# A change to a kernel

A Trainium2 kernel in Tile. Each change is traced through the code before it is run; then its result is given, and at the end why.

## The inputs

From the reference program:

~~~python
D_MODEL = 1024
BATCH = 1
SEQ = 512
DEPTH = 2
HEAD_DIM = 64
D_MIX = D_MODEL
N_HEADS_A = 4
N_HEADS_B = 4
N_HEADS_C = D_MIX // HEAD_DIM - N_HEADS_A - N_HEADS_B
ROPE_DIM = HEAD_DIM // 4
ROPE_THETA = 500000.0
MOBA_BLOCK = 256
MOBA_TOPK = 3
DSA_TOPK = 256
IDX_HEADS = 8
IDX_DIM = 64
Q_BLOCK = 128
D_FF = 2816
N_MOD = 9
RMS_EPS = 1e-6
NEG = -1e30
kernel_name = "hymba_style_moba_dsa_stickbreaking_macaron"
SPLIT_SIZES = (N_HEADS_A * HEAD_DIM, N_HEADS_A * HEAD_DIM, N_HEADS_A * HEAD_DIM,
               N_HEADS_B * HEAD_DIM, N_HEADS_B * HEAD_DIM, N_HEADS_B * HEAD_DIM,
               IDX_HEADS * IDX_DIM, IDX_DIM, IDX_HEADS,
               N_HEADS_C * HEAD_DIM, N_HEADS_C * HEAD_DIM, N_HEADS_C * HEAD_DIM)
D_IN = sum(SPLIT_SIZES)
_drawn_inputs = setup_inputs
def setup_inputs(seed: int = 0) -> dict:
    key = jax.random.key(seed)
    ks = jax.random.split(key, 12)
    f32 = jnp.float32
    x = jax.random.normal(ks[0], (BATCH, SEQ, D_MODEL), f32)
    c = jax.random.normal(ks[1], (BATCH, D_MODEL), f32)
    w_ada = jax.random.normal(ks[2], (DEPTH, D_MODEL, N_MOD * D_MODEL), f32) * D_MODEL ** -0.5
    b_ada = 0.01 * jax.random.normal(ks[3], (DEPTH, N_MOD * D_MODEL), f32)
    norm_g = 1.0 + 0.02 * jax.random.normal(ks[4], (DEPTH, 3, D_MODEL), f32)
    w_in = jax.random.normal(ks[5], (DEPTH, D_MODEL, D_IN), f32) * D_MODEL ** -0.5
    qk_g = 1.0 + 0.02 * jax.random.normal(ks[6], (DEPTH, 4, HEAD_DIM), f32)
    out_g = 1.0 + 0.02 * jax.random.normal(ks[7], (DEPTH, D_MIX), f32)
    w_out = jax.random.normal(ks[8], (DEPTH, D_MIX, D_MODEL), f32) * D_MIX ** -0.5
    ffn_w1 = jax.random.normal(ks[9], (DEPTH, 2, D_MODEL, D_FF), f32) * D_MODEL ** -0.5
    ffn_w3 = jax.random.normal(ks[10], (DEPTH, 2, D_MODEL, D_FF), f32) * D_MODEL ** -0.5
    ffn_w2 = jax.random.normal(ks[11], (DEPTH, 2, D_FF, D_MODEL), f32) * D_FF ** -0.5
    return {"x": x, "c": c, "w_ada": w_ada, "b_ada": b_ada, "norm_g": norm_g, "w_in": w_in,
            "qk_g": qk_g, "out_g": out_g, "w_out": w_out, "ffn_w1": ffn_w1,
            "ffn_w3": ffn_w3, "ffn_w2": ffn_w2}
def setup_inputs(seed=0):
    import zlib
    import numpy as np
    out = dict(_drawn_inputs(seed))
    spreads = {}
    factors = {'b_ada': 2.696, 'norm_g': 2.812, 'qk_g': 8.0, 'out_g': 3.873}
    for name, (base, spread) in spreads.items():
        noise = np.random.default_rng([zlib.crc32(name.encode()), seed]).standard_normal(out[name].shape)
        drawn = base * np.exp(spread * noise) if base else spread * noise
        out[name] = __import__('jax').numpy.asarray(drawn.astype(out[name].dtype))
    for name, factor in factors.items():
        out[name] = (out[name] * factor).astype(out[name].dtype)
    return out
~~~

## The kernel

This version passes the check below. Lines that stand in the diff are not repeated here, as marked.

~~~python
from contextlib import ExitStack
import numpy as np
import concourse.bass as bass
import concourse.tile as tile
from concourse import mybir
F32 = mybir.dt.float32
F32R = mybir.dt.float32r
I32 = mybir.dt.int32
AF = mybir.ActivationFunctionType
# ... lines 10 to 16 stand in the diff
D = 1024
KC = D // P
FF = 2816
NF = FF // P
HALF = NF // 2
DEPTH = 2
NMOD = 9
HD = 64
RD = 16
EPS = 1e-6
NEG = -1e30
TAKEN = -3e38
TOPK = 128
# ... lines 30 to 39 stand in the diff
        for fc in range(hf * HALF, (hf + 1) * HALF):
            for w in ("ffn_w1", "ffn_w3"):
                yield [(w, (l, f), k, ((fc * P, (fc + 1) * P),)) for k in range(KC)]
        flat = [("ffn_w2", (l, f), k, ((m * P, (m + 1) * P),))
                for m in range(KC) for k in range(hf * HALF, (hf + 1) * HALF)]
        for i in range(0, len(flat), 8):
            yield flat[i:i + 8]
def cols_blocks(l, ranges):
    n = sum(b - a for a, b in ranges)
    per = 1024 // n
    for k in range(0, KC, per):
        yield [("w_in", (l,), kk, ranges) for kk in range(k, min(k + per, KC))]
MIX_GROUPS = {
    "qi0": ((QI, QI + 256),),
    "qi1": ((QI + 256, QI + 512),),
    "kiv": ((KI, KI + 72), (VC, VC + 256)),
    "vc": ((VC + 256, VC + 512),),
    "va": ((VA, VA + 256),),
    "vb": ((VB, VB + 256),),
}
for _j in range(2):
    MIX_GROUPS["qka%d" % _j] = ((QA + _j * P, QA + (_j + 1) * P), (KA + _j * P, KA + (_j + 1) * P))
    MIX_GROUPS["qkb%d" % _j] = ((QB + _j * P, QB + (_j + 1) * P), (KB + _j * P, KB + (_j + 1) * P))
for _j in range(4):
    MIX_GROUPS["qc%d" % _j] = ((QC + _j * P, QC + (_j + 1) * P),)
    MIX_GROUPS["kc%d" % _j] = ((KCC + _j * P, KCC + (_j + 1) * P),)
MIX_ORDER = ["kiv", "qi0", "qi1", "qc0", "kc0", "qc1", "kc1", "qc2", "kc2", "vc", "qc3", "kc3",
             "qka0", "va", "qka1", "qkb0", "vb", "qkb1"]
# ... lines 68 to 74 stand in the diff
    for l in range(DEPTH):
        out += list(ffn_blocks(l, 0))
        out += list(mix_blocks(l))
        out += list(ffn_blocks(l, 1))
    return out
PIECES = weight_pieces()
class Net:
    def __init__(self, tc, ctx, io):
        self.tc, self.nc, self.ctx, self.io = tc, tc.nc, ctx, io
        self.n = 0
        self.cp = ctx.enter_context(tc.tile_pool(name="consts", bufs=1))
# ... lines 86 to 92 stand in the diff
    def name(self, s):
        self.n += 1
        return "%s_%d" % (s, self.n)
    def t(self, pool, tag, shape, dt=F32, bufs=1):
        return pool.tile(shape, dt, tag=tag, name=self.name(tag), bufs=bufs)
    def setup(self):
# ... lines 99 to 106 stand in the diff
        self.qkg = ld("qkg", [P, DEPTH, 4, HD], io["qk_g"])
        self.rope = ld("rope", [P, 2, NT, RD], io["rope"])
# ... lines 109 to 121 stand in the diff
        self.piece += 1
        blocks = PIECES[self.piece]
        n = sum(sum(b - a for a, b in blk[3]) for blk in blocks)
        raw = self.t(self.wp, "raw", [P, 1024], bufs=3)
        nc.sync.dma_start(raw[:, :n], self.io["w"][self.piece, :, :n])
        hi = self.t(self.wp, "whi", [P, 1024], F32R, bufs=4)
        lo = self.t(self.wp, "wlo", [P, 1024], F32R, bufs=4)
        nc.scalar.copy(hi[:, :n], raw[:, :n])
        nc.vector.tensor_sub(lo[:, :n], raw[:, :n], hi.bitcast(F32)[:, :n])
        c = 0
        for blk in blocks:
            w = sum(b - a for a, b in blk[3])
            self.queue.append((blk, hi[:, c:c + w], lo[:, c:c + w]))
            c += w
    def weight(self, *key):
        if not self.queue:
            self.load_piece()
        blk, hi, lo = self.queue.pop(0)
        assert blk == key, (blk, key)
        return hi, lo
    def mm3(self, out, l, r, start, stop, **kw):
        mm = self.nc.tensor.matmul
        mm(out, l[0], r[0], start=start, stop=False, **kw)
        mm(out, l[0], r[1], start=False, stop=False, **kw)
        mm(out, l[1], r[0], start=False, stop=stop, **kw)
    def rsqrt(self, ss, shape, inv):
        nc = self.nc
        mk = lambda tag: self.t(self.sp, "%s%d" % (tag, int(np.prod(shape[1:]))), shape, bufs=2)
        v, y, u = mk("rv"), mk("ry"), mk("ru")
        nc.vector.tensor_scalar(v, ss, inv, EPS, op0=ALU.mult, op1=ALU.add)
        nc.vector.tensor_scalar(y.bitcast(I32), v.bitcast(I32), -0.5, float(0x5F3759DF),
                                op0=ALU.mult, op1=ALU.add)
        for _ in range(3):
            nc.vector.tensor_mul(u, y, y)
            nc.vector.scalar_tensor_tensor(u, u, -0.5, v, op0=ALU.mult, op1=ALU.mult)
            nc.vector.scalar_tensor_tensor(y, u, 1.5, y, op0=ALU.add, op1=ALU.mult)
        return y
    def ada(self, l, v):
        nc, fp = self.nc, self.fp
        acc = self.t(fp, "adacc", [P, D], bufs=1)
        for k in range(KC):
            if k == KC // 2:
                yield
            w = self.t(fp, "adaw", [P, D], bufs=3)
            nc.sync.dma_start(w, self.io["w_ada"][l, k * P:(k + 1) * P, v * D:(v + 1) * D])
            s = self.silc[:, k:k + 1]
            if k == 0:
                nc.vector.tensor_scalar(acc, w, s, None, op0=ALU.mult)
            else:
                nc.vector.scalar_tensor_tensor(acc, w, s, acc, op0=ALU.mult, op1=ALU.add)
        m = self.cp.tile([P, KC], F32, name="mod_%d_%d" % (l, v))
        for b in range(2):
            ps = self.t(self.ps, "b", [P, 4, P], bufs=8)
            for i in range(4):
                j = 4 * b + i
                nc.tensor.transpose(ps[:, i, :], acc[:, j * P:(j + 1) * P], self.ident)
            nc.vector.tensor_reduce(m[:, 4 * b:4 * b + 4], ps, axis=AX.X, op=ALU.add)
        nc.vector.tensor_add(m, m, self.bada[:, l, v, :])
        kind = v % 3
        if kind == 1:
            nc.vector.scalar_tensor_tensor(m, m, 1.0, self.normg[:, l * 3 + v // 3, :],
                                           op0=ALU.add, op1=ALU.mult)
        elif v in (2, 8):
            nc.vector.tensor_scalar(m, m, 0.5, None, op0=ALU.mult)
        self.mod[l, v] = m
        yield
    def ada_all(self, items):
        for l, v in items:
            yield from self.ada(l, v)
    def norm_begin(self):
        self.nacc = self.t(self.fp, "nacc", [P, S], bufs=1)
    def norm_add(self, m):
        nc = self.nc
        if m == 0:
            nc.scalar.activation(self.nacc, self.x[m], AF.Square)
        else:
            sq = self.t(self.fp, "nsq", [P, S], bufs=2)
            nc.scalar.activation(sq, self.x[m], AF.Square)
            nc.vector.tensor_add(self.nacc, self.nacc, sq)
    def norm_end(self, l, i):
        nc = self.nc
        ss = self.t(self.ps, "b", [P, NT, 2], bufs=8)
        for t in range(NT):
            nc.tensor.matmul(ss[:, t, :], self.nacc[:, t * P:(t + 1) * P], self.ones2,
                             start=True, stop=True)
# ... lines 207 to 214 stand in the diff
            tt = self.t(self.fp, "nt", [P, S], bufs=2)
            nc.vector.scalar_tensor_tensor(tt, self.x[k], a[:, k:k + 1], bc,
                                           op0=ALU.mult, op1=ALU.mult)
            hi = self.t(self.hp, "hh", [P, S], F32R, bufs=8)
            lo = self.t(self.hp, "hl", [P, S], F32R, bufs=8)
            nc.scalar.activation(hi, tt, AF.Identity, bias=b[:, k:k + 1])
            nc.vector.scalar_tensor_tensor(lo, tt, b[:, k:k + 1], hi.bitcast(F32),
                                           op0=ALU.add, op1=ALU.subtract)
            self.h.append((hi, lo))
    def ffn(self, l, f, filler):
        nc = self.nc
        for hf in range(2):
            g = []
            for fc in range(hf * HALF, (hf + 1) * HALF):
                pp = []
                for w in ("ffn_w1", "ffn_w3"):
                    ps = self.t(self.ps, "b", [P, S], bufs=8)
                    for k in range(KC):
                        wt = self.weight(w, (l, f), k, ((fc * P, (fc + 1) * P),))
                        self.mm3(ps, wt, self.h[k], k == 0, k == KC - 1)
                    pp.append(ps)
                sl = self.t(self.fp, "sil", [P, S], bufs=2)
                nc.scalar.activation(sl, pp[0], AF.Silu)
                gf = self.t(self.fp, "gf", [P, S], bufs=2)
                nc.vector.tensor_mul(gf, sl, pp[1])
                hi = self.t(self.fp, "gh", [P, S], F32R, bufs=HALF + 3)
                lo = self.t(self.fp, "gl", [P, S], F32R, bufs=HALF + 3)
                nc.scalar.copy(hi, gf)
                nc.vector.tensor_sub(lo, gf, hi.bitcast(F32))
                g.append((hi, lo))
                next(filler, None)
            gate = self.mod[l, 2 if f == 0 else 8]
            if hf == 1:
                self.norm_begin()
            for m in range(KC):
                ps = self.t(self.ps, "b", [P, S], bufs=8)
                for j in range(HALF):
                    wt = self.weight("ffn_w2", (l, f), hf * HALF + j, ((m * P, (m + 1) * P),))
                    self.mm3(ps, wt, g[j], j == 0, j == HALF - 1)
                nc.vector.scalar_tensor_tensor(self.x[m], ps, gate[:, m:m + 1], self.x[m],
                                               op0=ALU.mult, op1=ALU.add)
                if hf == 1:
                    yield m
    def open_ffn(self, es):
# ... lines 259 to 266 stand in the diff
        ws = [self.weight("w_in", (l,), k, rng) for k in range(KC)]
        for t in tiles:
            ps = self.t(self.pb, "b", [P, S], bufs=2)
            tok = slice(t * P, (t + 1) * P)
            for k in range(KC):
                hk = (self.h[k][0][:, tok], self.h[k][1][:, tok])
                self.mm3(ps[:, :n], hk, ws[k], k == 0, k == KC - 1)
            evac(t, ps)
    def proj_feat(self, l, grp):
        rng = MIX_GROUPS[grp]
        ps = self.t(self.pb, "b", [P, S], bufs=2)
# ... lines 278 to 291 stand in the diff
        ts = slice(tiles[0], tiles[-1] + 1)
        half = RD // 2
        bc = lambda i, s: self.rope[:, i, ts, None, s].to_broadcast([P, n, heads, s.stop - s.start])
        a = self.t(self.mp, "rl", [P, n, heads, RD], bufs=2)
        b = self.t(self.mp, "rl", [P, n, heads, RD], bufs=2)
        nc.vector.tensor_mul(a, x[:, :, :, 0:RD], bc(0, slice(0, RD)))
        nc.vector.tensor_mul(b[:, :, :, 0:half], x[:, :, :, half:RD], bc(1, slice(0, half)))
        nc.vector.tensor_mul(b[:, :, :, half:RD], x[:, :, :, 0:half], bc(1, slice(half, RD)))
        nc.vector.tensor_add(x[:, :, :, 0:RD], a, b)
    def to_feat(self, src, tiles):
        ps = self.t(self.pb, "b", [P, S], bufs=2)
        for t in tiles:
            self.nc.tensor.transpose(ps[:, t * P:(t + 1) * P], src(t), self.ident)
        lo = tiles[0] * P
        nc = self.nc
        hi_t = self.t(self.mp, "qk", [P, S], F32R, bufs=10)
        lo_t = self.t(self.mp, "qk", [P, S], F32R, bufs=10)
        nc.scalar.copy(hi_t[:, lo:], ps[:, lo:])
# ... lines 310 to 420 stand in the diff
            nc.scalar.copy(ki[:, t, 0, :], ps[:, 0:HD])
            nc.scalar.copy(self.wi[:, t, :], ps[:, HD:HD + NIH])
            for i, j in enumerate((4, 5)):
                c = HD + NIH + i * P
                self.put_v(self.v[j], t, ps[:, c:c + P])
        self.proj_tok(l, "kiv", range(NT), evac)
        self.do_rope(ki[:, :, 0:1, :], 1, list(range(NT)))
        nc.vector.tensor_copy(ki[:, :, 1, :], ki[:, :, 0, :])
        yield
        yield self.to_feat(lambda t: ki[:, t, :, :].rearrange("p a b -> p (a b)"), range(NT))
    def index_q(self, l, g):
        nc = self.nc
        tiles = range(1, NT)
        raw = self.t(self.mp, "tok", [P, NT, 256], bufs=2)
        self.proj_tok(l, "qi%d" % g, tiles, lambda t, ps: nc.scalar.copy(raw[:, t, :], ps[:, :256]))
# ... lines 436 to 461 stand in the diff
        for _ in range(TOPK // 8):
            m8 = self.t(self.sp, "m8", [P, 8], bufs=2)
            nc.vector.max(m8, sc)
            nc.vector.match_replace(sc, m8, sc, TAKEN)
        nc.vector.tensor_scalar(sc, sc, TAKEN / 2, NEG, op0=ALU.is_gt, op1=ALU.mult)
    def gains(self, l, gi):
        nc = self.nc
        g = self.t(self.mp, "gq", [P, 2, 2, HD], bufs=1)
        src = lambda i: self.qkg[:, l, gi + i, None, :].to_broadcast([P, 2, HD])
        nc.gpsimd.tensor_scalar(g[:, 0], src(0), HD ** -0.5, None, op0=ALU.mult)
        nc.gpsimd.tensor_copy(g[:, 1], src(1))
        return g.rearrange("p a h d -> p (a h) d")
    def qk_ab(self, l, grp, gains):
        nc, mp = self.nc, self.mp
        raw = self.t(mp, "tok", [P, NT, 256], bufs=2)
        ss = self.t(mp, "qss", [P, NT, 4], bufs=2)
        def evac(t, ps):
            nc.scalar.copy(raw[:, t, :], ps[:, :256])
            sq = self.t(mp, "rl", [P, 256], bufs=2)
            nc.scalar.activation(sq, ps[:, :256], AF.Square)
            nc.vector.tensor_reduce(ss[:, t, :], sq.rearrange("p (h d) -> p h d", d=HD),
                                    axis=AX.X, op=ALU.add)
        self.proj_tok(l, grp, range(NT), evac)
        y = self.rsqrt(ss, [P, NT, 4], 1.0 / HD)
        for t in range(NT):
            r3 = raw[:, t, :].rearrange("p (h d) -> p h d", d=HD)
            nc.vector.tensor_mul(r3, r3, y[:, t, :, None].to_broadcast([P, 4, HD]))
            nc.vector.tensor_mul(r3, r3, gains)
        self.do_rope(raw.rearrange("p t (h d) -> p t h d", d=HD), 4, list(range(NT)))
        yield
        yield [self.to_feat(lambda t: raw[:, t, j * P:(j + 1) * P], range(NT)) for j in range(2)]
    def qk_c(self, l, j):
        nc = self.nc
        ps = self.proj_feat(l, "qc%d" % j)
        q = [self.t(self.mp, "qk", [P, S], F32R, bufs=10) for _ in range(2)]
        nc.scalar.activation(q[0], ps, AF.Copy, scale=HD ** -0.5)
        nc.vector.scalar_tensor_tensor(q[1], ps, HD ** -0.5, q[0].bitcast(F32),
                                       op0=ALU.mult, op1=ALU.subtract)
        return q, self.split(self.proj_feat(l, "kc%d" % j), "qk", S, 10)
    def v_pairs(self, l, grp, chunks):
        vs = {j: self.new_v() for j in chunks}
        self.proj_tok(l, grp, range(NT), lambda t, ps: [
            self.put_v(vs[j], t, ps[:, i * P:(i + 1) * P]) for i, j in enumerate(chunks)])
        self.v.update(vs)
    def mix(self, l):
        nc, tc = self.nc, self.tc
        self.o, self.score = {}, {}
        causal = lambda t: self.causal[:, S - P * (t + 1):]
        sparse = lambda t: causal(t) if t == 0 else self.score[t]
        with ExitStack() as es:
            self.mp = es.enter_context(tc.tile_pool(name=self.name("mp"), bufs=1))
            self.p3 = es.enter_context(tc.tile_pool(name=self.name("p3"), bufs=1, space=PSUM))
# ... lines 514 to 519 stand in the diff
            g0 = self.index_q(l, 0)
            next(g0)
            kf = next(gk)
            g1 = self.index_q(l, 1)
            next(g1)
# ... lines 525 to 603 stand in the diff
            self.norm_add(m)
        for _ in self.ada_all([(0, 0), (0, 1)]):
            pass
        self.norm_end(0, 0)
        for l in range(DEPTH):
            fill = self.ada_all([(0, v) for v in range(2, NMOD)] if l == 0 else [(1, 8)])
# ... lines 610 to 625 stand in the diff
            fill = self.ada_all([] if last else [(1, v) for v in range(NMOD - 1)])
            for m in self.ffn(l, 1, fill):
                if last:
                    nc.scalar.dma_start(io["out"][:, m, :], self.x[m])
                else:
                    self.norm_add(m)
            if not last:
                self.norm_end(l + 1, 0)
        es.close()
        assert self.piece == len(PIECES) - 1 and not self.queue
def constants():
    pos = np.arange(S, dtype=np.float32)
    inv = (np.float32(500000.0) ** (-np.arange(0, RD, 2, dtype=np.float32) / np.float32(RD))).astype(np.float32)
    ang = pos[:, None] * inv[None, :]
    cos, sin = np.cos(ang).astype(np.float32), np.sin(ang).astype(np.float32)
    rope = np.stack([np.concatenate([cos, cos], 1), np.concatenate([-sin, sin], 1)])
    rope = np.ascontiguousarray(rope.reshape(2, NT, P, RD).transpose(2, 0, 1, 3))
    m = np.zeros((P, 6, P), np.float32)
    i = np.arange(P)
    m[:, 0] = np.eye(P)
    m[:, 1] = np.where(i[:, None] >= i[None, :], -1.0, 0.0)
    m[:, 2] = -1.0
    m[:, 3] = np.where(i[:, None] >= i[None, :], NEG, 0.0)
    m[:, 4] = np.where(i[None, :] > i[:, None], NEG, 0.0)
    m[:, 5, 0:2] = 1.0
    m[:64, 5, 2] = 1.0
    m[64:, 5, 3] = 1.0
    return {"rope": rope, "cmat": m}
def lay_out(x, c, w_ada, b_ada, norm_g, w_in, qk_g, out_g, w_out, ffn_w1, ffn_w3, ffn_w2):
    src = {"w_in": w_in, "w_out": w_out, "ffn_w1": ffn_w1, "ffn_w3": ffn_w3, "ffn_w2": ffn_w2}
    w = np.zeros((len(PIECES), P, 1024), np.float32)
    for i, blocks in enumerate(PIECES):
        o = 0
        for name, idx, k, ranges in blocks:
            a = src[name][idx]
            for c0, c1 in ranges:
                w[i, :, o:o + c1 - c0] = a[k * P:(k + 1) * P, c0:c1]
                o += c1 - c0
    feat = lambda a: np.ascontiguousarray(
        np.moveaxis(a.reshape(*a.shape[:-1], -1, P), -1, 0))
    return {
        "x": np.ascontiguousarray(x[0].T.reshape(KC, P, S).transpose(1, 0, 2)),
        "c": np.ascontiguousarray(c[0].reshape(KC, P).T),
        "w_ada": w_ada,
        "b_ada": feat(b_ada).reshape(P, DEPTH, NMOD, KC),
        "norm_g": feat(norm_g).reshape(P, DEPTH * 3, KC),
        "out_g": feat(out_g),
        "qk_g": np.ascontiguousarray(np.broadcast_to(qk_g[None], (P,) + qk_g.shape)),
        "w": w,
        **constants(),
    }
def build(nc, arrays):
    io = {n: nc.dram_tensor("in_%s_dram" % n, a.shape, F32, kind="ExternalInput").ap()
          for n, a in arrays.items()}
    io["out"] = nc.dram_tensor("out_0_dram", (P, KC, S), F32, kind="ExternalOutput").ap()
    with tile.TileContext(nc) as tc, ExitStack() as ctx:
        Net(tc, ctx, io).run()
def kernel(**inputs):
    import concourse.bacc as bacc
    from concourse.bass_utils import run_bass_kernel_spmd
    arrays = lay_out(**{n: np.asarray(a) for n, a in inputs.items()})
    nc = bacc.Bacc("TRN2", target_bir_lowering=False, num_devices=1)
    build(nc, arrays)
    r = run_bass_kernel_spmd(nc, [{"in_%s_dram" % n: np.ascontiguousarray(a) for n, a in arrays.items()}],
                             core_ids=[0])
    o = r.results[0]["out_0_dram"]
    return np.ascontiguousarray(o.transpose(1, 0, 2).reshape(D, S).T)[None]
~~~

## The check

Each version is built for the chip and then run in the instruction-level simulator with its race detector on. The run must end, and the outputs must be finite and agree with the reference within bounds. A version can fail by a data race, a semaphore race, a deadlock, NaN or inf, wrong values, a read of memory that it has not written, or a refusal by the build. The simulator fills memory that was never written with NaN and refuses most reads of bytes that still belong to an earlier tile. Tile gives a tile its slot at its first write; tiles of one tag take their slots in the order in which the code first writes them, while other ready work may be reordered; a deadlock over slots is found when the kernel is built.

## Change 1, to the kernel above

~~~diff
--- before.py
+++ after.py
@@ -10,7 +10,6 @@
 ALU = mybir.AluOpType
 AX = mybir.AxisListType
 PSUM = bass.MemoryType.PSUM
-DRAM = bass.MemoryType.DRAM
 P = 128
 S = 512
 NT = S // P
@@ -30,10 +29,16 @@
 NIH = 8
 QA, KA, VA, QB, KB, VB, QI, KI, QC, KCC, VC, DIN = (
     0, 256, 512, 768, 1024, 1280, 1536, 2048, 2120, 2632, 3144, 3656)
-BLK = [(0, 0, 512), (1, 512, 384), (3, 896, 128), (2, 1024, 256)]
-OFF = {c: o for c, o, _ in BLK}
-WID = {c: w for c, _, w in BLK}
-TOT = 1280
+KEY_UNITS = [[(e, c, 512 * e + 256 * c, 384 * e + 256 * c, 256 - P * c) for e in range(2) for c in range(2)]]
+KEY_UNITS += [[(e, c, 256 * c, 256 * c, P if c == 3 else 256) for c in range(NT)] for e in range(2)]
+QUERY_UNITS = [[(e, t, 512 * e + 256 * (1 - t), 384 * e + 256 * (1 - t), P * (t + 1))
+                for e in range(2) for t in (1, 0)]]
+QUERY_UNITS += [[(e, t, 512 * (3 - t), 512 * (3 - t), P * (t + 1)) for t in (3, 2)] for e in range(2)]
+UW = 896
+def unit_psum(z, u):
+    return z.rearrange("p (a b) -> p a b", a=2)[:, :, :384] if u == 0 else z[:, :UW]
+def unit_sbuf(t, u):
+    return t[:, :768].rearrange("p (a b) -> p a b", a=2) if u == 0 else t[:, :UW]
 OUT_ORDER = [4, 5, 6, 7, 0, 1, 2, 3]
 def ffn_blocks(l, f):
     for hf in range(2):
@@ -68,7 +73,10 @@
 def mix_blocks(l):
     for g in MIX_ORDER:
         yield from cols_blocks(l, MIX_GROUPS[g])
-    for k in OUT_ORDER:
+    flat = [("w_out", (l,), k, ((m * P, (m + 1) * P),)) for m in range(KC) for k in OUT_ORDER[:6]]
+    for i in range(0, len(flat), 8):
+        yield flat[i:i + 8]
+    for k in OUT_ORDER[6:]:
         yield [("w_out", (l,), k, ((0, D),))]
 def weight_pieces():
     out = []
@@ -86,7 +94,7 @@
         self.wp = ctx.enter_context(tc.tile_pool(name="weights", bufs=1))
         self.hp = ctx.enter_context(tc.tile_pool(name="acts", bufs=1))
         self.sp = ctx.enter_context(tc.tile_pool(name="tiny", bufs=1))
-        self.dp = ctx.enter_context(tc.tile_pool(name="spill", bufs=1, space=DRAM))
+        self.x = [self.t(self.cp, "x", [P, S], bufs=KC) for _ in range(KC)]
         self.piece = -1
         self.queue = []
         self.setup()
@@ -99,8 +107,8 @@
         nc, cp, io = self.nc, self.cp, self.io
         ld = lambda nm, shape, src: (lambda x: (nc.sync.dma_start(x, src), x)[1])(cp.tile(shape, F32, name=nm))
         self.cvec = ld("cvec", [P, KC], io["c"])
-        self.cmat = ld("cmat", [P, 6, P], io["cmat"])
-        self.ident = self.cmat[:, 0, :]
+        self.ident = ld("ident", [P, P], io["cmat"][:, 0, :])
+        self.ones = ld("ones", [P, 4], io["cmat"][:, 5, 0:4])
         self.normg = ld("normg", [P, DEPTH * 3, KC], io["norm_g"])
         self.bada = ld("bada", [P, DEPTH, NMOD, KC], io["b_ada"])
         self.outg = ld("outg", [P, DEPTH, KC], io["out_g"])
@@ -109,13 +117,15 @@
         self.silc = cp.tile([P, KC], F32, name="silc")
         nc.scalar.activation(self.silc, self.cvec, AF.Silu)
         self.rmat = cp.tile([P, 4, P], F32R, name="rmat")
-        nc.vector.tensor_copy(self.rmat, self.cmat[:, 0:4, :])
+        for i in range(4):
+            m = self.t(self.wp, "raw", [P, P], bufs=3)
+            nc.sync.dma_start(m, io["cmat"][:, i, :])
+            nc.vector.tensor_copy(self.rmat[:, i, :], m)
         self.identr, self.tri, self.nones, self.maskc = (self.rmat[:, i, :] for i in range(4))
-        self.ones2 = self.cmat[:, 5, 0:2]
-        self.bones = self.cmat[:, 5, 2:4]
+        self.ones2, self.bones = self.ones[:, 0:2], self.ones[:, 2:4]
         self.causal = cp.tile([P, S], F32, name="causal")
-        nc.gpsimd.memset(self.causal, 0.0)
-        nc.gpsimd.tensor_copy(self.causal[:, S - P:], self.cmat[:, 4, :])
+        nc.gpsimd.memset(self.causal[:, :S - P], 0.0)
+        nc.sync.dma_start(self.causal[:, S - P:], io["cmat"][:, 4, :])
         self.mod = {}
     def load_piece(self):
         nc = self.nc
@@ -207,8 +217,8 @@
         y = self.rsqrt(ss[:, :, 0], [P, NT], 1.0 / D)
         bc = self.t(self.ps, "b", [P, S], bufs=8)
         for t in range(NT):
-            nc.tensor.matmul(bc[:, t * P:(t + 1) * P], y[:, t:t + 1].to_broadcast([P, P]),
-                             self.ident, start=True, stop=True)
+            nc.tensor.transpose(bc[:, t * P:(t + 1) * P], y[:, t:t + 1].to_broadcast([P, P]),
+                                self.ident)
         a, b = self.mod[l, 3 * i + 1], self.mod[l, 3 * i]
         self.h = []
         for k in range(KC):
@@ -259,8 +269,6 @@
         tc = self.tc
         self.fp = es.enter_context(tc.tile_pool(name=self.name("fp"), bufs=1))
         self.ps = es.enter_context(tc.tile_pool(name=self.name("ps"), bufs=1, space=PSUM))
-    def new_x(self):
-        self.x = [self.t(self.fp, "x", [P, S], bufs=8) for _ in range(KC)]
     def proj_tok(self, l, grp, tiles, evac):
         rng = MIX_GROUPS[grp]
         n = sum(b - a for a, b in rng)
@@ -278,14 +286,15 @@
         for k in range(KC):
             self.mm3(ps, self.weight("w_in", (l,), k, rng), self.h[k], k == 0, k == KC - 1)
         return ps
-    def split(self, src, tag, width, bufs, pool=None, shape=None):
-        nc = self.nc
-        pool = pool or self.mp
-        hi = self.t(pool, tag, shape or [P, width], F32R, bufs=bufs)
-        lo = self.t(pool, tag, shape or [P, width], F32R, bufs=bufs)
-        nc.scalar.copy(hi[:, :width], src)
-        nc.vector.tensor_sub(lo[:, :width], src, hi.bitcast(F32)[:, :width])
+    def split(self, src, tag, width, bufs, view=lambda t: t):
+        nc = self.nc
+        hi = self.t(self.mp, tag, [P, width], F32R, bufs=bufs)
+        lo = self.t(self.mp, tag, [P, width], F32R, bufs=bufs)
+        nc.scalar.copy(view(hi), src)
+        nc.vector.tensor_sub(view(lo), src, view(hi.bitcast(F32)))
         return hi, lo
+    def split_unit(self, src, u):
+        return self.split(src, "att", UW, 8, lambda t: unit_sbuf(t, u))
     def do_rope(self, x, heads, tiles):
         nc = self.nc
         n = len(tiles)
@@ -310,111 +319,115 @@
         nc.vector.tensor_sub(lo_t[:, lo:], ps[:, lo:], hi_t.bitcast(F32)[:, lo:])
         return hi_t, lo_t
     def new_v(self):
-        nc = self.nc
-        out = []
-        for _ in range(2):
-            v = self.t(self.mp, "v", [P, NT, 192], F32R, bufs=8)
-            nc.gpsimd.memset(v.bitcast(F32)[:, :, 64:128], 0.0)
-            out.append(v)
-        return out
+        return [self.t(self.mp, "v", [P, NT, P], F32R, bufs=8) for _ in range(2)]
     def put_v(self, v, t, ps):
-        nc = self.nc
-        pair = lambda ap: ap[:, t, :].rearrange("p (a b) -> p a b", b=64)[:, 0:3:2, :]
-        src = ps.rearrange("p (a b) -> p a b", b=64)
-        nc.scalar.copy(pair(v[0]), src)
-        nc.vector.tensor_sub(pair(v[1]), src, pair(v[0].bitcast(F32)))
-    def pv(self, ops, v, e, att, first, last):
-        cs = slice(64 * e, 64 * e + 128)
-        for c in range(NT):
-            o, w = OFF[c], WID[c]
-            vt = (v[0][:, c, cs], v[1][:, c, cs])
-            at = (att[0][:, o:o + w], att[1][:, o:o + w])
-            self.mm3(ops[:, c * P:], vt, at, first and c == 0, last and c == NT - 1,
-                     skip_group_check=True)
-    def finish_pair(self, l, chunk, v, heads):
-        nc = self.nc
-        z = heads[1][0]
-        ops = z[:, 0:S]
+        self.nc.scalar.copy(v[0][:, t, :], ps)
+        self.nc.vector.tensor_sub(v[1][:, t, :], ps, v[0].bitcast(F32)[:, t, :])
+    def unit_out(self, pair, u, z, att):
+        nc = self.nc
+        v = self.v[pair]
+        if u == 0:
+            self.o[pair] = self.t(self.mp, "osb", [P, S], bufs=5)
         for e in range(2):
-            self.pv(ops, v, e, heads[e][1], e == 0, e == 1)
-        o = self.t(self.mp, "osb", [P, S], bufs=6)
-        sq = self.t(self.mp, "of", [P, S], bufs=2)
-        nc.scalar.copy(o, ops)
-        nc.scalar.activation(sq, ops, AF.Square)
-        ss = z[:, S:S + 2 * NT].rearrange("p (t e) -> p t e", e=2)
+            blocks = [b for b in KEY_UNITS[u] if b[0] == e]
+            if not blocks:
+                continue
+            base = 512 * e if u == 0 else 0
+            ops = z[:, base:base + 256]
+            for i, (_, c, _, o, w) in enumerate(blocks):
+                self.mm3(ops[:, 256 - w:], (v[0][:, c, :], v[1][:, c, :]),
+                         (att[0][:, o:o + w], att[1][:, o:o + w]), i == 0, i == len(blocks) - 1,
+                         skip_group_check=True)
+            hs = slice(64 * e, 64 * e + 64)
+            nc.scalar.copy(self.o[pair][hs, 256 * (u > 0):256 * (u > 0) + 256], ops[hs])
+    def finish_pair(self, l, pair):
+        nc = self.nc
+        o = self.o[pair]
+        sq = self.t(self.mp, "of", [P, S], bufs=1)
+        nc.scalar.activation(sq, o, AF.Square)
+        f = self.t(self.pb, "b", [P, S], bufs=2)
+        ss = f[:, 0:2 * NT].rearrange("p (t e) -> p t e", e=2)
         for t in range(NT):
             nc.tensor.matmul(ss[:, t, :], sq[:, t * P:(t + 1) * P], self.bones, start=True, stop=True)
         y = self.rsqrt(ss, [P, NT, 2], 1.0 / HD)
-        yb = self.t(self.mp, "of", [P, NT, 2, HD], bufs=2)
+        yb = self.t(self.mp, "yb", [P, NT, 2, HD], bufs=1)
         nc.vector.tensor_copy(yb, y[:, :, :, None].to_broadcast([P, NT, 2, HD]))
-        bc = ops
         for t in range(NT):
-            nc.tensor.matmul(bc[:, t * P:(t + 1) * P], yb[:, t].rearrange("p a b -> p (a b)"),
-                             self.ident, start=True, stop=True)
-        nc.vector.scalar_tensor_tensor(o, o, self.outg[:, l, chunk:chunk + 1], bc,
+            nc.tensor.transpose(f[:, t * P:(t + 1) * P], yb[:, t].rearrange("p a b -> p (a b)"),
+                                self.ident)
+        nc.vector.scalar_tensor_tensor(o, o, self.outg[:, l, pair:pair + 1], f,
                                        op0=ALU.mult, op1=ALU.mult)
-        self.o[chunk] = o
-    def stick(self, q, k, e):
-        nc = self.nc
-        hs = slice(64 * e, 64 * e + 64)
-        z = self.t(self.p3, "z", [P, 1536], bufs=2)
-        for c, o, w in BLK:
-            kt = (k[0][hs, c * P:(c + 1) * P], k[1][hs, c * P:(c + 1) * P])
-            qt = (q[0][hs, c * P:], q[1][hs, c * P:])
-            self.mm3(z[:, o:o + w], kt, qt, c != 3, False, skip_group_check=True)
-            nc.tensor.matmul(z[:, o:o + P], self.identr, self.maskc, start=False, stop=True,
-                             skip_group_check=True)
-        zz = z[:, :TOT]
-        t = self.t(self.mp, "tf", [P, TOT], bufs=2)
+    def new_z(self):
+        return self.t(self.p3, "z", [P, 1024], bufs=3)
+    def stick(self, pair, q, k, u):
+        nc = self.nc
+        blocks = KEY_UNITS[u]
+        last = 2 if u == 0 else 4
+        z = self.new_z()
+        for e, c, o, _, w in blocks:
+            hs = slice(64 * e, 64 * e + 64)
+            q0 = last * P - w
+            self.mm3(z[:, o:o + w], (k[0][hs, c * P:(c + 1) * P], k[1][hs, c * P:(c + 1) * P]),
+                     (q[0][hs, q0:last * P], q[1][hs, q0:last * P]), o % 512 == 0, False,
+                     skip_group_check=True)
+            if q0 == c * P:
+                nc.tensor.matmul(z[:, o:o + P], self.identr, self.maskc, start=False, stop=True,
+                                 skip_group_check=True)
+        zz = unit_psum(z, u)
+        t = unit_sbuf(self.t(self.mp, "tf", [P, 1024], bufs=3), u)
         nc.scalar.activation(t, zz, AF.Abs)
         nc.scalar.activation(t, t, AF.Exp, scale=-1.0)
         nc.scalar.activation(t, t, AF.Ln, bias=1.0)
         nc.vector.scalar_tensor_tensor(t, zz, 0.0, t, op0=ALU.max, op1=ALU.add)
-        sp = self.split(t, "att", TOT, 6)
-        for c, o, w in BLK:
-            for c2 in range(c, NT):
-                o2, w2 = OFF[c2], WID[c2]
+        sp = self.split_unit(t, u)
+        for e, c, o, _, w in blocks:
+            later = [b for b in blocks if b[0] == e and b[1] >= c]
+            for _, c2, _, o2, w2 in later:
                 for i in range(2):
                     nc.tensor.matmul(z[:, o + w - w2:o + w], self.tri if c2 == c else self.nones,
                                      sp[i][:, o2:o2 + w2], start=False,
-                                     stop=(c2 == NT - 1 and i == 1), skip_group_check=True)
+                                     stop=(c2 == later[-1][1] and i == 1), skip_group_check=True)
         nc.scalar.activation(t, zz, AF.Exp)
-        return z, self.split(t, "att", TOT, 6)
-    def softmax(self, q, k, e, bias):
-        nc = self.nc
-        hs = slice(64 * e, 64 * e + 64)
-        z = self.t(self.p3, "z", [P, 1536], bufs=2)
-        sm = self.t(self.mp, "tf", [P, TOT], bufs=2)
-        mx = self.t(self.sp, "mx", [P, NT], bufs=2)
-        su = self.t(self.sp, "su", [P, NT], bufs=2)
-        for b, o, n in BLK:
-            t = NT - 1 - b
+        self.unit_out(pair, u, z, self.split_unit(t, u))
+    def soft_scores(self, q, k, u, bias):
+        nc = self.nc
+        blocks = QUERY_UNITS[u]
+        z = self.new_z()
+        sm = self.t(self.mp, "tf", [P, 1024], bufs=3)
+        mx = self.t(self.sp, "mx", [P, NT], bufs=3)
+        su = self.t(self.sp, "su", [P, NT], bufs=3)
+        nm = self.t(self.sp, "nm", [P, NT], bufs=3)
+        for e, t, o, _, n in blocks:
+            hs = slice(64 * e, 64 * e + 64)
             ts = slice(t * P, (t + 1) * P)
             self.mm3(z[:, o:o + n], (q[0][hs, ts], q[1][hs, ts]), (k[0][hs, :n], k[1][hs, :n]),
-                     b != 3, True, skip_group_check=True)
-        for b, o, n in BLK:
-            t = NT - 1 - b
-            nc.vector.tensor_tensor_reduce(sm[:, o:o + n], z[:, o:o + n], bias(t), 1.0, TAKEN,
-                                           op0=ALU.add, op1=ALU.max, accum_out=mx[:, t:t + 1])
-        nm = self.t(self.sp, "nm", [P, NT], bufs=2)
-        nc.vector.tensor_scalar(nm, mx, -1.0, None, op0=ALU.mult)
-        for b, o, n in BLK:
-            t = NT - 1 - b
-            nc.scalar.activation(sm[:, o:o + n], sm[:, o:o + n], AF.Exp, bias=nm[:, t:t + 1],
-                                 accum_out=su[:, t:t + 1])
-        nc.vector.reciprocal(su, su)
-        pt = self.t(self.p3, "z", [P, 1536], bufs=2)
-        for b, o, n in BLK:
-            t = NT - 1 - b
-            s = sm[:, o:o + n]
-            nc.vector.tensor_scalar(s, s, su[:, t:t + 1], None, op0=ALU.mult)
+                     o % 512 == 0, True, skip_group_check=True)
+        for i, (e, t, zo, o, n) in enumerate(blocks):
+            nc.vector.tensor_tensor_reduce(sm[:, o:o + n], z[:, zo:zo + n], bias(t), 1.0, TAKEN,
+                                           op0=ALU.add, op1=ALU.max, accum_out=mx[:, i:i + 1])
+        nb = len(blocks)
+        nc.vector.tensor_scalar(nm[:, :nb], mx[:, :nb], -1.0, None, op0=ALU.mult)
+        for i, (e, t, _, o, n) in enumerate(blocks):
+            nc.scalar.activation(sm[:, o:o + n], sm[:, o:o + n], AF.Exp, bias=nm[:, i:i + 1],
+                                 accum_out=su[:, i:i + 1])
+        nc.vector.reciprocal(su[:, :nb], su[:, :nb])
+        for i, (e, t, _, o, n) in enumerate(blocks):
+            nc.vector.tensor_scalar(sm[:, o:o + n], sm[:, o:o + n], su[:, i:i + 1], None,
+                                    op0=ALU.mult)
+        return sm
+    def soft_out(self, pair, u, sm):
+        last = 2 if u == 0 else 4
+        koff = {(e, c): (o, w) for e, c, o, _, w in KEY_UNITS[u]}
+        z = self.new_z()
+        for e, t, _, o, n in QUERY_UNITS[u]:
             for c in range(t + 1):
-                oo = OFF[c] + (t - c) * P
-                nc.tensor.transpose(pt[:, oo:oo + P], s[:, c * P:(c + 1) * P], self.ident)
-        return pt, self.split(pt[:, :TOT], "att", TOT, 6)
+                ko, w = koff[e, c]
+                oo = ko + w - (last - t) * P
+                self.nc.tensor.transpose(z[:, oo:oo + P], sm[:, o + c * P:o + (c + 1) * P], self.ident)
+        self.unit_out(pair, u, z, self.split_unit(unit_psum(z, u), u))
     def index_k(self, l):
         nc, mp = self.nc, self.mp
-        ki = self.t(mp, "ki", [P, NT, 2, HD], bufs=1)
+        ki = self.t(mp, "tok", [P, NT, 2, HD], bufs=2)
         self.wi = self.t(mp, "wi", [P, NT, NIH], bufs=1)
         self.v = {j: self.new_v() for j in (4, 5)}
         def evac(t, ps):
@@ -436,26 +449,26 @@
         self.do_rope(raw[:, 1:].rearrange("p t (h d) -> p t h d", d=HD), 4, list(tiles))
         yield
         yield [self.to_feat(lambda t: raw[:, t, j * P:(j + 1) * P], tiles) for j in range(2)]
-    def index_head(self, head, hs, qf, kf):
-        nc = self.nc
-        tiles = range(1, NT)
-        z = self.t(self.p3, "z", [P, 1536], bufs=2)
-        r = self.t(self.mp, "tf", [P, TOT], bufs=2)
-        for b, o, n in BLK:
-            t = NT - 1 - b
-            if t in tiles:
+    def index_heads(self, heads, qf, kf):
+        units = [[(h, 1, 512 * (h % 2) + 128 * (h % 4 // 2 * 2), 256) for h in heads]]
+        units += [[(h, 3, 0, 512), (h, 2, 512, 384)] for h in heads]
+        nc = self.nc
+        for blocks in units:
+            n = max(o + w for _, _, o, w in blocks)
+            z = self.new_z()
+            r = self.t(self.mp, "tf", [P, 1024], bufs=3)
+            for h, t, o, w in blocks:
+                hs = slice(64 * (h % 2), 64 * (h % 2) + 64)
                 ts = slice(t * P, (t + 1) * P)
-                self.mm3(z[:, o:o + n], (qf[0][hs, ts], qf[1][hs, ts]),
-                         (kf[0][hs, :n], kf[1][hs, :n]), True, True)
-        for sl in (slice(0, 896), slice(1024, TOT)):
-            nc.scalar.activation(r[:, sl], z[:, sl], AF.Relu)
-        for b, o, n in BLK:
-            t = NT - 1 - b
-            if t in tiles:
+                qt = qf[h // 2]
+                self.mm3(z[:, o:o + w], (qt[0][hs, ts], qt[1][hs, ts]),
+                         (kf[0][hs, :w], kf[1][hs, :w]), o % 512 == 0, True, skip_group_check=True)
+            nc.scalar.activation(r[:, :n], z[:, :n], AF.Relu)
+            for h, t, o, w in blocks:
                 sc = self.score[t]
                 nc.vector.scalar_tensor_tensor(
-                    sc, r[:, o:o + n], self.wi[:, t, head:head + 1],
-                    self.causal[:, S - n:] if head == 0 else sc, op0=ALU.mult, op1=ALU.add)
+                    sc, r[:, o:o + w], self.wi[:, t, h:h + 1],
+                    self.causal[:, S - w:] if h == 0 else sc, op0=ALU.mult, op1=ALU.add)
     def topk(self, t):
         nc = self.nc
         sc = self.score[t]
@@ -514,6 +527,7 @@
             self.pb = es.enter_context(tc.tile_pool(name=self.name("pb"), bufs=1, space=PSUM))
             for t in range(1, NT):
                 self.score[t] = self.t(self.mp, "sc%d" % t, [P, P * (t + 1)], bufs=1)
+            tc.keep_in_program_order(nc.scalar.preload_act_table_set("natural_log_exp_and_others"))
             qk = {}
             gk = self.index_k(l)
             next(gk)
@@ -525,79 +539,99 @@
             qf = next(g0)
             qk[4] = self.qk_c(l, 0)
             qf += next(g1)
-            for i in range(NIH):
-                self.index_head(i, slice(64 * (i % 2), 64 * (i % 2) + 64), qf[i // 2], kf)
-            def stick_pair(c):
-                return [self.stick(*qk[c], e) for e in range(2)]
-            def soft_pair(c):
-                return [self.softmax(*qk[c], e, causal if c < 2 else sparse) for e in range(2)]
-            def finish(c, zs):
-                self.finish_pair(l, c, self.v[c], zs)
-            zs = stick_pair(4)
-            finish(4, zs)
+            self.index_heads(range(4), qf, kf)
+            self.index_heads(range(4, 8), qf, kf)
+            def sticks(c):
+                for u in range(3):
+                    self.stick(c, *qk[c], u)
+            def softs(c):
+                bias = causal if c < 2 else sparse
+                prev = None
+                for u in range(3):
+                    sm = self.soft_scores(*qk[c], u, bias)
+                    if prev:
+                        self.soft_out(c, *prev)
+                    prev = (u, sm)
+                self.soft_out(c, *prev)
+            def finish(c):
+                self.finish_pair(l, c)
+            sticks(4)
             qk[5] = self.qk_c(l, 1)
-            zs = stick_pair(5)
-            finish(5, zs)
+            sticks(5)
+            finish(4)
             qk[6] = self.qk_c(l, 2)
             self.v_pairs(l, "vc", (6, 7))
-            zs = stick_pair(6)
-            finish(6, zs)
+            sticks(6)
+            finish(5)
             qk[7] = self.qk_c(l, 3)
             ga = self.gains(l, 0)
             a0 = self.qk_ab(l, "qka0", ga)
             next(a0)
-            zs = stick_pair(7)
-            finish(7, zs)
+            sticks(7)
+            finish(6)
             self.v_pairs(l, "va", (0, 1))
             qk[0] = next(a0)
             a1 = self.qk_ab(l, "qka1", ga)
             next(a1)
-            zs = soft_pair(0)
-            finish(0, zs)
+            softs(0)
+            finish(7)
             gb = self.gains(l, 2)
             b0 = self.qk_ab(l, "qkb0", gb)
             next(b0)
             qk[1] = next(a1)
-            zs = soft_pair(1)
-            finish(1, zs)
+            softs(1)
             self.v_pairs(l, "vb", (2, 3))
+            finish(0)
             qk[2] = next(b0)
             b1 = self.qk_ab(l, "qkb1", gb)
             next(b1)
             for t in range(1, NT):
                 self.topk(t)
-            zs = soft_pair(2)
-            finish(2, zs)
+            softs(2)
+            finish(1)
             qk[3] = next(b1)
-            zs = soft_pair(3)
-            finish(3, zs)
             oo = {}
-            for c in OUT_ORDER:
-                hi = self.t(self.hp, "hh", [P, S], F32R, bufs=8)
-                lo = self.t(self.hp, "hl", [P, S], F32R, bufs=8)
-                nc.scalar.copy(hi, self.o[c])
-                nc.vector.tensor_sub(lo, self.o[c], hi.bitcast(F32))
-                oo[c] = (hi, lo)
+            for c in OUT_ORDER[:6]:
+                oo[c] = self.split_o(c)
+            softs(3)
+            finish(2)
+            self.out_first(l, oo)
+            finish(3)
+            for c in OUT_ORDER[6:]:
+                oo[c] = self.split_o(c)
         return oo
+    def split_o(self, c):
+        nc = self.nc
+        hi = self.t(self.hp, "hh", [P, S], F32R, bufs=8)
+        lo = self.t(self.hp, "hl", [P, S], F32R, bufs=8)
+        nc.scalar.copy(hi, self.o[c])
+        nc.vector.tensor_sub(lo, self.o[c], hi.bitcast(F32))
+        return hi, lo
+    def out_add(self, l, m, ps):
+        self.nc.vector.scalar_tensor_tensor(self.x[m], ps, self.mod[l, 5][:, m:m + 1], self.x[m],
+                                            op0=ALU.mult, op1=ALU.add)
+    def out_first(self, l, oo):
+        for m in range(KC):
+            ps = self.t(self.pb, "b", [P, S], bufs=2)
+            for i, c in enumerate(OUT_ORDER[:6]):
+                wt = self.weight("w_out", (l,), c, ((m * P, (m + 1) * P),))
+                self.mm3(ps, wt, oo[c], i == 0, i == 5)
+            self.out_add(l, m, ps)
     def out_proj(self, l, oo):
-        nc = self.nc
         pss = [self.t(self.ps, "b", [P, S], bufs=8) for _ in range(KC)]
-        for i, c in enumerate(OUT_ORDER):
+        for i, c in enumerate(OUT_ORDER[6:]):
             wh, wl = self.weight("w_out", (l,), c, ((0, D),))
             for m in range(KC):
                 ms = slice(m * P, (m + 1) * P)
-                self.mm3(pss[m], (wh[:, ms], wl[:, ms]), oo[c], i == 0, i == KC - 1)
-        gate = self.mod[l, 5]
+                self.mm3(pss[m], (wh[:, ms], wl[:, ms]), oo[c], i == 0, i == 1)
         self.norm_begin()
         for m in range(KC):
-            nc.vector.scalar_tensor_tensor(self.x[m], pss[m], gate[:, m:m + 1], self.x[m],
-                                           op0=ALU.mult, op1=ALU.add)
+            self.out_add(l, m, pss[m])
             self.norm_add(m)
     def run(self):
         nc, io = self.nc, self.io
         es = ExitStack()
         self.open_ffn(es)
-        self.new_x()
         self.norm_begin()
         for m in range(KC):
             nc.scalar.dma_start(self.x[m], io["x"][:, m, :])
@@ -610,16 +644,10 @@
             for m in self.ffn(l, 0, fill):
                 self.norm_add(m)
             self.norm_end(l, 1)
-            sp = self.dp.tile([P, KC, S], F32, name=self.name("xs"))
-            for m in range(KC):
-                nc.sync.dma_start(sp[:, m, :], self.x[m])
             es.close()
             oo = self.mix(l)
             es = ExitStack()
             self.open_ffn(es)
-            self.new_x()
-            for m in range(KC):
-                nc.sync.dma_start(self.x[m], sp[:, m, :])
             self.out_proj(l, oo)
             self.norm_end(l, 2)
             last = l == DEPTH - 1
~~~

### Trace

1. Hunks, in order.
- `DRAM` goes. `BLK/OFF/WID/TOT` become `KEY_UNITS`, `QUERY_UNITS`, `UW = 896`, `unit_psum`, `unit_sbuf`.
- `mix_blocks`: the first six `w_out` chunks become m-major 128-wide blocks.
- `self.x` moves to pool "consts"; the spill pool goes.
- setup: `ident`, `ones`, `rmat`, `causal` are loaded piecewise, `rmat` through tag "raw".
- `norm_end`, `finish_pair`: broadcast matmuls become transposes.
- `split` takes a `view`; v is [P,4,128].
- "z" is [P,1024], bufs 3; "tf" [P,1024], bufs 3; "att" 896 wide, bufs 8; "osb" 6 to 5; `ki` joins "tok".
- Index heads are grouped in fours; an activation table preload is added.
- `mix` is reordered; `split_o`, `out_first`, `out_add` are new; the spill in `run` goes.

2. Key tables. Unit 0, e=0: (c=0, 0, 0, 256), (c=1, 256, 256, 128). For e=1: PSUM 512 and 768, SBUF 384 and 640. PSUM fills 0..383 of each of two banks and SBUF 0..767, which are the spans of `unit_psum` and `unit_sbuf` as [P,2,384]. Units 1 and 2: offsets 0, 256, 512, 768, last width 128, end 896. No block crosses column 512.

3. `stick`. In unit 0, `q0 = last * P - w` is 0 and 128; both equal c*P, so both are masked. In unit 1, q0 is 256, 256, 256, 384; c=2 and c=3 are masked, while c=0 and c=1 lie wholly before the queries. Is an unstarted block at 256 safe? `o % 512 == 0` starts at the first block of each bank, clearing that bank's bits; the Trainium skill's PSUM page says a later matmul without first_mm overwrites where the bit is clear, then adds. Columns are disjoint, so the idiom holds.

4. Suffix sums. Unit 1, c=0, c2=3: `z[:, 128:256]` receives `sp[:, 768:896]`, query tile 3 only. Unit 0, e=1, c=0, c2=1: z 640..767 receives SBUF 640..767. Widths agree. `later` keeps the same e.

5. `unit_out`. The first block has w=256, so `ops[:, 256 - w:]` starts over all 256 columns; c=3 adds to columns 128..255. Unit 0 puts e=1 in bank 1. The 128-column v makes output rows of both heads, and only `ops[hs]` is copied, from partition 64 to partition 64 for e=1. Unit 0 writes queries 0..255 for both heads; units 1 and 2 write 256..511 for heads 0 and 1. All of `o` is written before `finish_pair` reads it. The removed zero memset served only the old 192-wide padding.

6. `soft_scores`, `soft_out`. Unit 0 has t=1 at 512e (256 wide) and t=0 at 512e+256 (128 wide); SBUF uses 384e. Four statistics columns fit in NT=4. `koff` takes field 2, the PSUM offset. Unit 1, t=3, c=0: 0+256-128=128; t=2, c=0: 0; t=3, c=3: 768. All 896 columns are written before the split reads them; in unit 0 all three 128-blocks per bank are. Closed.

7. `index_heads`. t=1 offsets are 0, 512, 256, 768 for heads 0..3, and again for 4..7. Even heads share row half 0 and bank 0, odd heads the other half and bank 1, so two row tiles do not meet in one bank. In the t=1 units starts fall on heads 0 and 1, and on 4 and 5. n is 1024 or 896, fully written. Head 0 comes first for each t, so `sc` starts from `causal`.

8. Transposes. `transpose(bc, y broadcast, ident)` gives in.T @ identity, hence y[n] in each row, as the matmul did; fp32 throughout. In `finish_pair`, `rsqrt` consumes `ss` before the transposes overwrite `f`; the tracked dependency orders it.

9. Weights. 48 flat blocks make 6 pieces of 1024 columns, m outer, c inner; `out_first` asks in that order. Then two `((0, D),)` pieces match `out_proj` with chunks 2 and 3. Gate times two partial sums equals the old gated sum.

10. "osb" has 5 slots for 8 tiles in the order 4,5,6,7,0,1,2,3. o[1] is first written in `softs(1)` and needs o[4] released, whose last reader is `split_o(4)`, much later in the code. Can that cycle? `split_o(4)` needs an "hh" slot, so h[0] must be finished, whose last reader is the qkb1 projection, also after `softs(1)`. That projection's "b" predecessors are: vb (v slots freed by sticks 6 and 7), `finish(0)` (o[0] is the fifth tile), and the b0 features ("qk" slots freed by `softs(0)`; qk[1] and qk[2] use 8 of 10). Its "tok" slot comes from a1, whose features precede `softs(1)`. `finish(1)` follows it in tag "b". None needs o[1] or z, so the chain has no cycle, given that other ready work may be reordered. o[2] waits for `split_o(5)` and o[3] for `split_o(6)`, each closed by finishes already done.

11. Other tags. `ki`, g0, g1 use two "tok" slots; `kf = next(gk)` precedes g1's write. g1's four "qk" tiles follow 10 live ones, but index heads 0..3 free g0's four, and those heads need no g1 data. z order is scores0, scores1, out0, scores2, out1, out2 with 3 slots: scores2 needs only the reduction of scores0. "tf" drains at each `soft_out`. PSUM: 3×2 banks + 2 = 8.

12. SBUF in `mix`, in bytes. consts: x 16384, ident 512, rmat 2048, causal 2048, qkg 2048, rope 512, modulations 576, bada 576, normg 192, outg 64, three small 96: 25056. weights 12288+16384+16384=45056. acts 32768. tiny 768+64+288=1120. mp: rl 2048, qk 20480, tok 8192, wi 128, v 16384, osb 10240, of 2048, yb 2048, tf 12288, att 28672, gq 1024, qss 128, sc 4608: 108288. Total 212288 against about 212,800: about 500 bytes spare. The ffn pool is 92160, smaller. It fits, barely; the builder's own small constants are not printed.

13. Names. `self.wp` exists before `setup`; `self.n` and `cp` before `self.x`. The `cmat` attribute, `new_x`, `dp`, `pv` and `OFF` have no remaining users. `split(..., "qk", S, 10)` fits the new signature. `causal` is fully covered by the memset of 0..383 and the DMA of 384..511. `preload_act_table_set` and `keep_in_program_order` are builder calls that the printed lines do not define; the natural-log/exp set name is in the Trainium skill's ScalarE page. Semaphores remain Tile's.

14. Weighing. No certain fault was found. The riskiest new access is the first write of o[1] into a five-slot tag; it is closed by `split_o(4)` depending on `finish(4)` and the qkb1 projection, which need nothing from `softs(1)`. Behind it stand the margin of about 500 bytes (a refusal) and the preload call. The forecast is a pass, with a slot deadlock or space refusal as the residual risk.

Verdict before the run: it passes the check (chance of passing: 77 in 100).

### Result

The version passed the check.

## Why change 1 passed

A near version failed with a data race:

~~~text
PsumBankConflict: PSUM bank conflict (core 0): PE WRITE(z_612_3376) and the earlier PE WRITE(z_612_3376) both use PSUM bank 0, partitions 0-31, and nothing orders them: the earlier instruction is PE instruction #1980 and engine PE is only synchronized with PE instructions through #1952. PSUM collision: two Tensor Engine matmuls from different row tiles (stationary operands at SBUF partitions 0 and 64, tiling mode 64x128) write the same PSUM bank quadrant (partitions 0-127 and 0-127) without ordering. The PE array runs different row tiles of one tiling mode concurrently; on trn2 this is NRT error 1004 (PSUM_COLLISION) at 4 or more fp32 columns per matmul and silently wrong sums at 1-2 columns [cut]
~~~

From that version to this one (the hunks that bear on the fault; 7 others are left out):

~~~diff
--- before.py
+++ after.py
@@ -30,16 +30,14 @@
 QA, KA, VA, QB, KB, VB, QI, KI, QC, KCC, VC, DIN = (
     0, 256, 512, 768, 1024, 1280, 1536, 2048, 2120, 2632, 3144, 3656)
-KEY_UNITS = [
-    [(0, 0, 0, 256), (1, 0, 256, 256), (0, 1, 512, 128), (1, 1, 640, 128)],
-    [(0, 0, 0, 256), (0, 1, 256, 256), (0, 2, 512, 256), (0, 3, 768, 128)],
-    [(1, 0, 0, 256), (1, 1, 256, 256), (1, 2, 512, 256), (1, 3, 768, 128)],
-]
-QUERY_UNITS = [
-    [(0, 1, 0, 256), (1, 1, 256, 256), (0, 0, 512, 128), (1, 0, 640, 128)],
-    [(0, 3, 0, 512), (0, 2, 512, 384)],
-    [(1, 3, 0, 512), (1, 2, 512, 384)],
-]
-WIDTH = [768, 896, 896]
+KEY_UNITS = [[(e, c, 512 * e + 256 * c, 384 * e + 256 * c, 256 - P * c) for e in range(2) for c in range(2)]]
+KEY_UNITS += [[(e, c, 256 * c, 256 * c, P if c == 3 else 256) for c in range(NT)] for e in range(2)]
+QUERY_UNITS = [[(e, t, 512 * e + 256 * (1 - t), 384 * e + 256 * (1 - t), P * (t + 1))
+                for e in range(2) for t in (1, 0)]]
+QUERY_UNITS += [[(e, t, 512 * (3 - t), 512 * (3 - t), P * (t + 1)) for t in (3, 2)] for e in range(2)]
 UW = 896
+def unit_psum(z, u):
+    return z.rearrange("p (a b) -> p a b", a=2)[:, :, :384] if u == 0 else z[:, :UW]
+def unit_sbuf(t, u):
+    return t[:, :768].rearrange("p (a b) -> p a b", a=2) if u == 0 else t[:, :UW]
 OUT_ORDER = [4, 5, 6, 7, 0, 1, 2, 3]
 def ffn_blocks(l, f):
@@ -452,9 +451,9 @@
         yield [self.to_feat(lambda t: raw[:, t, j * P:(j + 1) * P], tiles) for j in range(2)]
     def index_heads(self, heads, qf, kf):
-        units = [[(h, 1, 256 * i, 256) for i, h in enumerate(heads)]]
+        units = [[(h, 1, 512 * (h % 2) + 128 * (h % 4 // 2 * 2), 256) for h in heads]]
         units += [[(h, 3, 0, 512), (h, 2, 512, 384)] for h in heads]
         nc = self.nc
         for blocks in units:
-            n = blocks[-1][2] + blocks[-1][3]
+            n = max(o + w for _, _, o, w in blocks)
             z = self.new_z()
             r = self.t(self.mp, "tf", [P, 1024], bufs=3)
~~~

It holds because no PSUM bank takes score writes from two row tiles in one unit. Heads occupy partitions 0–63 or 64–127, so score matmuls use row tile 0 or 64. The first unit of `index_heads` puts head h at `512 * (h % 2) + 128 * (h % 4 // 2 * 2)`: heads 0 to 3 start at 0, 512, 256, 768, even heads in one bank and odd in the other. `KEY_UNITS` and `QUERY_UNITS` likewise place e=1 at `512 * e` in unit 0; later units hold one head each.

The near version packed head i at `256 * i`, so heads 0 and 1 share a bank. Its tables did the same with `(0, 0, 0, 256), (1, 0, 256, 256)` and `(0, 1, 0, 256), (1, 1, 256, 256)`. The message names partitions 0 and 64, tiling mode 64x128, one z tile, bank 0. It does not name the call; heads 0 and 1 in `index_heads` are likely, being first in code order to use z.

The rule stands in the message and in the Trainium skill's PSUM page: different row tiles may not write one bank at the same time, and software must order them. Disjoint columns do not help. On a chip (not run) the near version risks error 1004.

The trace in hindsight. The forecast was right. Step 7 decided it: "so two row tiles do not meet in one bank". Steps 2 and 6 give the matching offsets for `stick` and `soft_scores` (e=1 from 512), and step 3 checks only the written bits; none asks the row-tile question there, so it was closed at one of three sites. The words "None needs o[1] or z" in step 10 hold only for the z tiles of `softs(1)` and later: `softs(0)`, on which that chain rests, uses earlier ones. The recount agrees: 212288 bytes, about 500 spare, 48 blocks in 6 pieces, 8 PSUM banks. Step 13 rested on unprinted builder calls for the table preload. The result settles the doubts for build and simulator: the `o[1]` slot chain has no cycle, the space fits, and the preload is accepted. Step 14 ranked the slot chain as riskiest; the near failure points at the bank layout instead.

To carry over. When a change packs several heads' 64-row matmuls into one PSUM tile, list for each bank the start partitions of the stationary operands at every call site; two different row tiles of one tiling mode in one bank quadrant need an order or separate banks or quadrants, even on disjoint columns.
